# A change to a kernel

A Trainium2 kernel in raw Bass for eight cores. Each change is traced through the code before it is run; then its result is given, and at the end why.

## The inputs

From the reference program:

~~~python
D_MODEL = 1024
BATCH = 8
SEQ = 2048
DEPTH = 1
DEC_BATCH = 16
DEC_SEQ = 2048
MIX_WIDTH = D_MODEL
RET_WIDTH = MIX_WIDTH // 2
SSM_WIDTH = MIX_WIDTH - RET_WIDTH
RET_HEADS = 4
RET_HEAD_DIM = RET_WIDTH // RET_HEADS
RET_CHUNK = 128
ROPE_BASE = 10000.0
SSM_GROUP = 16
SSM_GROUPS = SSM_WIDTH // SSM_GROUP
SSM_STATE = 64
DT_MIN = 1e-3
DT_MAX = 1e-1
D_FF = 2816
CONV_WIDTH = 3
EPS = 1e-6
IN_WIDTH = 4 * RET_WIDTH + SSM_WIDTH
def setup_inputs(seed: int = 0) -> dict:
    key = jax.random.key(seed)
    ks = jax.random.split(key, 24)
    f32 = jnp.float32
    nrm = lambda k, s, sc: jax.random.normal(k, s, f32) * sc
    n_idx = jnp.arange(SSM_STATE, dtype=f32)
    sdir = (DEPTH, 2, SSM_GROUPS)
    return {
        "x_prompt": jax.random.normal(ks[0], (BATCH, SEQ, D_MODEL), f32),
        "x_sample": jax.random.normal(ks[1], (DEC_BATCH, DEC_SEQ, D_MODEL), f32),
        "norm_mix": 1.0 + nrm(ks[2], (DEPTH, D_MODEL), 0.02),
        "w_in": nrm(ks[3], (DEPTH, D_MODEL, IN_WIDTH), D_MODEL ** -0.5),
        "ret_gn_gain": 1.0 + nrm(ks[4], (DEPTH, RET_WIDTH), 0.02),
        "s5_lambda_re": -0.5 + nrm(ks[5], sdir + (SSM_STATE,), 0.01),
        "s5_lambda_im": math.pi * n_idx + nrm(ks[6], sdir + (SSM_STATE,), 0.01),
        "s5_log_dt": jax.random.uniform(ks[7], sdir, f32, math.log(DT_MIN), math.log(DT_MAX)),
        "s5_B_re": nrm(ks[8], sdir + (SSM_STATE, SSM_GROUP), (2 * SSM_GROUP) ** -0.5),
        "s5_B_im": nrm(ks[9], sdir + (SSM_STATE, SSM_GROUP), (2 * SSM_GROUP) ** -0.5),
        "s5_C_re": nrm(ks[10], sdir + (SSM_GROUP, SSM_STATE), SSM_STATE ** -0.5),
        "s5_C_im": nrm(ks[11], sdir + (SSM_GROUP, SSM_STATE), SSM_STATE ** -0.5),
        "s5_D": nrm(ks[12], (DEPTH, SSM_WIDTH), 1.0),
        "s5_glu_w": nrm(ks[13], (DEPTH, SSM_WIDTH, SSM_WIDTH), SSM_WIDTH ** -0.5),
        "s5_glu_b": nrm(ks[14], (DEPTH, SSM_WIDTH), 0.01),
        "w_out": nrm(ks[15], (DEPTH, MIX_WIDTH, D_MODEL), MIX_WIDTH ** -0.5),
        "norm_ffn": 1.0 + nrm(ks[16], (DEPTH, D_MODEL), 0.02),
        "w_up": nrm(ks[17], (DEPTH, D_MODEL, 2 * D_FF), D_MODEL ** -0.5),
        "conv_w": nrm(ks[18], (DEPTH, CONV_WIDTH, 2 * D_FF), CONV_WIDTH ** -0.5),
        "conv_b": nrm(ks[19], (DEPTH, 2 * D_FF), 0.01),
        "w_down": nrm(ks[20], (DEPTH, D_FF, D_MODEL), D_FF ** -0.5),
        "norm_final": 1.0 + nrm(ks[21], (D_MODEL,), 0.02),
    }
~~~

## The kernel

This version passes the check below. Parts that the changes do not touch are left out, as marked.

~~~python
import math
import contextlib
import numpy as np
import concourse.bass as bass
import concourse.mybir as mybir
from concourse.alu_op_type import AluOpType as ALU
from concourse.bass_utils import run_bass_kernel_spmd
F32 = mybir.dt.float32
BF16 = mybir.dt.bfloat16
AF = mybir.ActivationFunctionType
EPS = 1e-6
L = 2048
DM = 1024
NSEQ = 3
NCORES = 8
DFF = 2816
NCT = 22
LN_G = [math.log(1.0 - 2.0 ** (-5.0 - h)) for h in range(4)]
G256 = [math.exp(256.0 * lg) for lg in LN_G]
LNSC = math.log(128.0 ** -0.5)
TWO_PI = 2.0 * math.pi
MAGIC = 12582912.0
SIN_SCALE = 6.283185
WIN_COLS = 3584
WIN = 410
WINDOWS = [(a, min(a + WIN, L)) for a in range(0, L, WIN)]
GROUPS = [(0, 1), (2, 3), (4,)]
TILES = [range(0, 6), range(6, 12), range(12, 16)]
RING = 1024
NPAIR = NCT // 2
NWU = 3
SCAN = [("in", j) for j in range(1, 8)] + [("across", j) for j in range(1, 16)] + [("carry", j) for j in range(7)]
SCAN_AT = {(0, 0): range(0, 2), (0, 3): range(2, 3), (0, 6): range(3, 4), (0, 9): range(4, 5), (0, 13): range(5, 6), (0, 17): range(6, 7)}
# ... lines 34 to 36 left out
FS_AT = {(3, 12): 0, (3, 14): 1, (3, 16): 2, (3, 18): 3, (4, 2): 4, (4, 3): 5, (4, 4): 6, (4, 5): 7}
class Sig:
    def __init__(self, nc, st, name, counts, step=1):
        self.sem = st.enter_context(nc.semaphore(name))
        self.name = name
        self.step = step
        self.n = 0
        self.old = counts.get(name)
        self.now = {}
        counts[name] = self.now
    def __call__(self, *key):
        self.n += self.step
        self.now[key] = self.n
        return self.sem, self.step
    def __getitem__(self, key):
        if not isinstance(key, tuple):
            key = (key,)
        if self.old is None:
            return self.sem, 1
        return self.sem, self.old[key]
class Mem:
    def __init__(self, big, cap):
        self.big = big
        self.cap = cap
        self.top = 0
        self.hw = 0
    def alloc(self, nbytes, dt=BF16, pattern=None, **kw):
        nbytes = (nbytes + 63) // 64 * 64
        off = self.top
        self.top += nbytes
        self.hw = max(self.hw, self.top)
        assert self.top <= self.cap, ("SBUF overflow", self.top, self.cap)
        ap = self.big[:, off // 2:(off + nbytes) // 2]
        if dt is F32:
            ap = ap.bitcast(F32)
        if pattern is not None:
            ap = ap.rearrange(pattern, **kw)
        return ap
def emit(nc, counts):
    def din(name, shape, dt=F32):
        return nc.dram_tensor(name, list(shape), dt, kind="ExternalInput").ap()
    x_d = din("x", [NSEQ, L, DM])
    y_d = nc.dram_tensor("y", [NSEQ, L, DM], F32, kind="ExternalOutput").ap()
# ... lines 80 to 99 left out
    wI = nc.dram_tensor("wI_s", [128, 8 * WIN_COLS], BF16).ap()
    wG = nc.dram_tensor("wG_s", [512, 512], BF16).ap()
    wO = nc.dram_tensor("wO_s", [DM, DM], BF16).ap()
    wU = nc.dram_tensor("wU_s", [128, NPAIR * 4096], BF16).ap()
    wD = nc.dram_tensor("wD_s", [DFF, DM], BF16).ap()
    x1_d = nc.dram_tensor("x1_s", [NSEQ, L, DM], F32).ap()
    s5taps = nc.dram_tensor("s5taps_s", [16, 32 * 496], BF16).ap()
    s5sum = nc.dram_tensor("s5sum_s", [128, 16384], BF16).ap()
    s5far = nc.dram_tensor("s5far_s", [128, 16384], BF16).ap()
    CAP = 207 * 1024
    with contextlib.ExitStack() as st:
        big = st.enter_context(nc.sbuf_tensor("big", [128, CAP // 2], BF16))
        ph = [st.enter_context(nc.psum_tensor("ph%d" % i, [128, 1024], F32)) for i in range(4)]
        M = Mem(big, CAP)
        def sig(name, step=1):
            return Sig(nc, st, name, counts, step)
        def pbf(i):
            return ph[i // 2][:, i % 2 * 512:(i % 2 + 1) * 512]
        def pbb(i):
            return pbf(i).bitcast(BF16)
        H0, H1 = slice(0, 64), slice(64, 128)
        ident = M.alloc(256)
# ... lines 122 to 124 left out
        COS = M.alloc(4096)
        SINS = M.alloc(4096)
        Dm = M.alloc(4 * 384 * 4, F32, "p (h n) -> p h n", h=4)
        XI = M.alloc(4096, F32, "p (h n) -> p h n", h=4)
        ZFB = M.alloc(64, F32)
# ... lines 130 to 135 left out
        MPB = M.alloc(9 * 256, F32, "p (q r g) -> p q r g", q=9, r=2)
        stat = M.alloc(6 * 16 * 4, F32, "p (a i) -> p a i", a=6)
        MBASE = M.top
        def at(kb, nbytes, dt=BF16, pattern=None, **kw):
            M.top = MBASE + int(kb * 1024)
            return M.alloc(nbytes, dt, pattern, **kw)
        CE, CLSC, CMH = 0, 1, 2
# ... lines 143 to 165 left out
        EB = [M.alloc(2048, F32, "p (g t) -> p g t", g=32) for _ in range(2)]
        EC = [M.alloc(2048, F32, "p (g t) -> p g t", g=32) for _ in range(2)]
# ... lines 168 to 182 left out
        FB = [M.alloc(8192, BF16, "p (r m) -> p r m", r=2) for _ in range(2)]
        FC = [M.alloc(16384, F32, "p (r m) -> p r m", r=2) for _ in range(2)]
# ... lines 185 to 188 left out
        V = at(32, 16384, BF16, "p (i c) -> p i c", i=16)
# ... lines 190 to 192 left out
        UJ = at(48, 16384, BF16, "p (k g m) -> p k g m", k=2, g=32)
# ... lines 194 to 196 left out
        NX = 4
# ... lines 198 to 220 left out
        on = [M.alloc(2048, F32) for _ in range(2)]
        Fs = at(80, 16384, BF16, "p (m j) -> p m j", m=64)
        WFr = [at(96 + 16 * i, 16384, BF16, "p (g m) -> p g m", g=32) for i in range(2)]
        WX = at(48, 32 * 384 * 2, BF16, "p (g m) -> p g m", g=32)
        YJ = at(128.5, 16384, BF16, "p (t c) -> p t c", t=16)
# ... lines 226 to 230 left out
        hbs2 = [at(132 + 2 * i, 2048) for i in range(2)]
# ... lines 232 to 235 left out
        wdn = at(44, NCT * 2048, BF16, "p (c n) -> p c n", c=NCT)
        h2T = at(88, 32768, BF16, "p (k t) -> p k t", k=8)
        wup = [at(kb, 8192, BF16, "p (k v n) -> p k v n", k=8, v=2) for kb in (152.5, 132.5, 140.5)]
# ... lines 239 to 250 left out
        cv_o, cv_up, cv_dn, cv_g = sig("cv_o", 16), sig("cv_up", 16), sig("cv_dn", 16), sig("cv_g", 16)
# ... lines 252 to 260 left out
        p_grp, a_gs, v_r, g_rot, g_qf, g_qb = sig("p_grp"), sig("a_gs"), sig("v_r"), sig("g_rot"), sig("g_qf"), sig("g_qb")
        p_trk, a_K, p_kv, v_R, a_Rbf = sig("p_trk"), sig("a_K"), sig("p_kv"), sig("v_R"), sig("a_Rbf")
        p_sc, v_Sm, p_o, a_sq, p_mean = sig("p_sc"), sig("v_Sm"), sig("p_o"), sig("a_sq"), sig("p_mean")
        a_oln, a_ors, v_on, g_mixr, v_scan = sig("a_oln"), sig("a_ors"), sig("v_on"), sig("g_mixr"), sig("v_scan")
        g_fz, a_Fs, l_wx, l_wf = sig("g_fz"), sig("a_Fs"), sig("l_wx", 16), [sig("l_wf%d" % i, 16) for i in range(2)]
        p_y, a_YJ, v_YJ, p_try, a_yg = sig("p_y"), sig("a_YJ"), sig("v_YJ"), sig("p_try"), sig("a_yg")
        l_gluw, p_glu, a_gt, g_mixs, v_mixs = sig("l_gluw", 16), sig("p_glu"), sig("a_gt"), sig("g_mixs"), sig("v_mixs")
        l_wo, l_nf, l_xr = sig("l_wo", 16), sig("l_nf", 16), [sig("l_xr%d" % i, 16) for i in range(2)]
        p_op, v_x1, a_ss2, g_rs2, v_hb2 = sig("p_op"), sig("v_x1"), sig("a_ss2"), sig("g_rs2"), sig("v_hb2")
        p_tr2, a_h2T, st_x1 = sig("p_tr2"), sig("a_h2T"), [sig("st_x1%d" % i, 16) for i in range(3)]
        l_wup, l_wdn, l_nfb = [sig("l_wup%d" % i, 16) for i in range(NWU)], sig("l_wdn", 16), sig("l_nfb", 16)
        p_z, a_z, v_c1, v_c2 = sig("p_z"), sig("a_z"), sig("v_c1"), sig("v_c2")
        a_gl, g_aT, p_dn, v_x2, l_x1 = sig("a_gl"), sig("g_aT"), sig("p_dn"), sig("v_x2"), [sig("l_x1%d" % i, 16) for i in range(3)]
        a_ss3, g_rs3, v_yo, st_y = sig("a_ss3"), sig("g_rs3"), sig("v_yo"), [sig("st_y%d" % i, 16) for i in range(2)]
        UNIT_V, UNIT_U = 20480, 24576
        def unit_q(which, h):
            return (which * 4 + h) * 2048
        def unit_g(h):
            return 16384 + h * 1024
        def wI_unit(off, ncols):
            return wI[:, off:off + 8 * ncols].rearrange("p (k c) -> p k c", k=8)
        def w_in_cols(c0, ncols):
            return w_in_d.rearrange("(k p) c -> p k c", p=128)[:, :, c0:c0 + ncols]
        def done_by(a, v, n):
            return a if n % 2 == 0 else v
# ... lines 286 to 349 left out
        def sp_heads(sync, s):
            for h in range(1, 4):
                load_head(sync, s, h, "g")
                load_head(sync, s, h, "k")
                load_head(sync, s, h, "q")
# ... lines 355 to 368 left out
            sync.wait_ge(*p_try[s, 3, 1])
            sync.dma_start(out=nffnb, in_=nffn_d.partition_broadcast(128)).then_inc(*l_nf(s))
        def sp_outproj(sync, s):
            for i in range(17):
                if i < 16:
                    if i >= 2:
                        sync.wait_ge(*v_x1[s, i - 2, 1])
                    sync.dma_start(out=xt2[i % 2], in_=x_d[s, i * 128:(i + 1) * 128, :]).then_inc(*l_xr[i % 2](s, i))
                if i == 2:
                    if s == 0:
                        sync.wait_ge(*cv_dn[0])
                    sync.wait_ge(*v_mixs[s, 14])
                    sync.wait_ge(*g_mixs[s, 15])
                    sync.dma_start(out=wdn, in_=wD.rearrange("(c p) n -> p c n", p=128)).then_inc(*l_wdn(s))
                if i >= 1:
                    sync.wait_ge(*v_x1[s, i - 1, 1])
                    sync.dma_start(out=x1_d[s, (i - 1) * 128:i * 128, :], in_=x1[(i - 1) % 3]).then_inc(*st_x1[(i - 1) % 3](s, i - 1))
        def sp_ffn(sync, s):
            sync.wait_ge(*v_hb2[s, 15])
            sync.wait_ge(*p_tr2[s, 15])
            if s == 0:
                sync.wait_ge(*cv_up[NPAIR - 1, 1])
            def load_wup(gi, cp):
                n = gi * NPAIR + cp
                if n >= NWU:
                    pg, pc = divmod(n - NWU, NPAIR)
                    sync.wait_ge(*p_z[s, GROUPS[pg][-1], pc * 2 + 1, 1])
                sync.dma_start(out=wup[n % NWU].rearrange("p k v n -> p (k v n)"), in_=wU[:, cp * 4096:(cp + 1) * 4096]).then_inc(*l_wup[n % NWU](s, n))
            def load_x1(i):
                if i >= 3:
                    sync.wait_ge(*v_yo[s, i - 3])
                else:
                    sync.wait_ge(*st_x1[15 % 3][s, 15])
                    sync.wait_ge(*st_x1[14 % 3][s, 14])
                    sync.wait_ge(*st_x1[13 % 3][s, 13])
                sync.dma_start(out=x1[i % 3], in_=x1_d[s, i * 128:(i + 1) * 128, :]).then_inc(*l_x1[i % 3](s, i))
            def store_y(gi):
                for i in TILES[gi]:
                    sync.wait_ge(*v_yo[s, i])
                    sync.dma_start(out=y_d[s, i * 128:(i + 1) * 128, :], in_=yo[i % 2]).then_inc(*st_y[i % 2](s, i))
                    if i + 3 < 16:
                        load_x1(i + 3)
            for gi in range(len(GROUPS)):
                for cp in range(NWU):
                    load_wup(gi, cp)
                if gi == 0:
                    for i in range(3):
                        load_x1(i)
                    sync.dma_start(out=nfbc, in_=nfin_d.partition_broadcast(128)).then_inc(*l_nfb(s))
                else:
                    store_y(gi - 1)
                for cp in range(NWU, NPAIR):
                    load_wup(gi, cp)
            store_y(len(GROUPS) - 1)
        def pool_program(gpsimd):
            for k, v in cvals.items():
                gpsimd.memset(cst[:, k:k + 1], float(v)).then_inc(*c_cst(k))
            gpsimd.memset(identf, 0.0).then_inc(*c_pool("id0"))
            gpsimd.wait_ge(*c_pool["id0"])
            gpsimd.affine_select(out=identf, in_=identf, pattern=[[-1, 128]], compare_op=ALU.not_equal, fill=1.0, base=0,
                                 channel_multiplier=1).then_inc(*c_pool("identf"))
            gpsimd.memset(onesm, 1.0 / 128.0).then_inc(*c_pool("onesm"))
            gpsimd.iota(out=pidx[:, 0:1], pattern=[[0, 1]], base=0, channel_multiplier=1, allow_small_or_imprecise_dtypes=True).then_inc(*c_pool("pidx"))
            gpsimd.iota(out=lidx, pattern=[[1, 2048]], base=0, channel_multiplier=0, allow_small_or_imprecise_dtypes=True).then_inc(*c_pool("lidx"))
            gpsimd.iota(out=nd, pattern=[[1, 384]], base=-128, channel_multiplier=-1, allow_small_or_imprecise_dtypes=True).then_inc(*c_pool("nd"))
            gpsimd.iota(out=nidx, pattern=[[1, 256]], base=0, channel_multiplier=0, allow_small_or_imprecise_dtypes=True).then_inc(*c_pool("nidx"))
            gpsimd.dma_start(out=wI_unit(UNIT_V, 512), in_=w_in_cols(2560, 512)).then_inc(*cv_v(0))
            gpsimd.dma_start(out=wI_unit(UNIT_U, 512), in_=w_in_cols(3072, 512)).then_inc(*cv_u(0))
            for h in range(4):
                gpsimd.dma_start(out=wI_unit(unit_g(h), 128), in_=w_in_cols(2048 + h * 128, 128)).then_inc(*cv_h[h](0))
                gpsimd.dma_start(out=wI_unit(unit_q(1, h), 256), in_=w_in_cols(1024 + h * 256, 256)).then_inc(*cv_h[h](1))
                gpsimd.dma_start(out=wI_unit(unit_q(0, h), 256), in_=w_in_cols(h * 256, 256)).then_inc(*cv_h[h](2))
            gpsimd.wait_ge(*c_dve["pw"])
            for ri, PW in enumerate((PWr, PWi)):
                gpsimd.tensor_copy(out=EB[ri][H0, :, :], in_=PW[H0, 15::-1, :].rearrange("p q g -> p g q")).then_inc(*c_et("B", ri, 0))
                gpsimd.tensor_copy(out=EB[ri][H1, :, :], in_=PW[H1, 0:16, :].rearrange("p q g -> p g q")).then_inc(*c_et("B", ri, 1))
            for ri, PW in enumerate((PWr, PWi)):
                gpsimd.tensor_copy(out=EC[ri][H0, :, :], in_=PW[H0, 1:17, :].rearrange("p q g -> p g q")).then_inc(*c_et("C", ri, 0))
                gpsimd.tensor_copy(out=EC[ri][H1, :, :], in_=PW[H1, 16:0:-1, :].rearrange("p q g -> p g q")).then_inc(*c_et("C", ri, 1))
            for q in range(4):
                gpsimd.wait_ge(*a_sT[q, 3])
                gpsimd.dma_start(out=s5sum[:, q * 4096:(q + 1) * 4096], in_=stgB[q % 2]).then_inc(*st_sum[q % 2](q))
            gpsimd.dma_start(out=wO, in_=w_out_d).then_inc(*cv_o(0))
            gpsimd.dma_start(out=wG, in_=glu_w_d).then_inc(*cv_g(0))
            far_v = s5far.rearrange("p (r q m) -> p r q m", r=2, q=4)
            for q in range(4):
                gpsimd.wait_ge(*a_far[q, 1])
                gpsimd.dma_start(out=far_v[:, :, q, :], in_=stgC[q % 2]).then_inc(*st_far[q % 2](q))
            gpsimd.wait_ge(*a_tap[31])
            gpsimd.dma_start(out=s5taps, in_=taps[0:16, :, :].rearrange("p g m -> p (g m)")).then_inc(*st_tap(0))
            for s in range(NSEQ):
                for i in range(16):
                    rstd(gpsimd, a_ss[s, i], g_rs(s, i), 0, i)
                pool_heads(gpsimd, s)
                pool_glu(gpsimd, s)
                for i in range(16):
                    rstd(gpsimd, a_ss2[s, i], g_rs2(s, i), 2, i)
                pool_ffn(gpsimd, s)
        def rstd(gpsimd, squares, done, a, i):
            gpsimd.wait_ge(*squares)
            gpsimd.tensor_single_scalar(out=stat[:, a, i:i + 1], in_=stat[:, a, i:i + 1], scalar=EPS, op=ALU.add).then_inc(*g_eps(a, g_eps.n))
            gpsimd.wait_ge(g_eps.sem, g_eps.n)
            gpsimd.tensor_tensor(out=stat[:, a + 1, i:i + 1], in0=stat[:, a, i:i + 1], in1=cst[:, CMH:CMH + 1], op=ALU.pow).then_inc(*done)
        def convert_wup(gpsimd, cp, vg):
            dst = wU[:, cp * 4096:(cp + 1) * 4096].rearrange("p (k v n) -> p k v n", k=8, v=2)[:, :, vg, :]
            src = w_up_d.rearrange("(k p) n -> p k n", p=128)[:, :, vg * DFF + cp * 256:vg * DFF + (cp + 1) * 256]
            gpsimd.dma_start(out=dst, in_=src).then_inc(*cv_up(cp, vg))
        def pool_heads(gpsimd, s):
            for hh in range(5):
# ... lines 478 to 508 left out
        def pool_glu(gpsimd, s):
# ... lines 510 to 516 left out
            if s == 0:
                for c in range(2):
                    gpsimd.dma_start(out=wD[c * 1408:(c + 1) * 1408, :], in_=w_down_d[c * 1408:(c + 1) * 1408, :]).then_inc(*cv_dn(c - 1))
            for n in range(1, 16, 2):
                tb, ct = divmod(n, 4)
# ... lines 522 to 524 left out
        def pool_ffn(gpsimd, s):
            for gi, grp in enumerate(GROUPS):
                if gi > 0:
                    for i in TILES[gi - 1]:
                        rstd(gpsimd, a_ss3[s, i], g_rs3(s, i), 4, i)
                    gpsimd.wait_ge(*p_dn[s, TILES[gi - 1][-1]])
                for k, (c, w) in enumerate((c, w) for c in range(NCT) for w in grp):
                    a, b = WINDOWS[w]
# ... lines 533 to 535 left out
                    if cut < b:
                        inst = gpsimd.tensor_tensor(out=aT[:, c, 0:b - cut], in0=glb[k % 2][:, cut - a:b - a], in1=acc[k % 2][0][:, cut - a:b - a], op=ALU.mult)
                    inst.then_inc(*g_aT(s, w, c))
            for i in TILES[-1]:
                rstd(gpsimd, a_ss3[s, i], g_rs3(s, i), 4, i)
        def act_program(scalar):
            act_setup(scalar)
            for s in range(NSEQ):
                act_norm(scalar, s)
                act_u(scalar, s)
                act_heads(scalar, s)
                act_s5out(scalar, s)
                act_outproj(scalar, s)
                act_ffn(scalar, s)
        def act_setup(scalar):
# ... lines 551 to 565 left out
            for k in ("sin", "cos"):
                scalar.wait_ge(*c_dve[k + "_arg"])
                scalar.activation(out=ta if k == "sin" else tb_, in_=ta if k == "sin" else tb_, func=AF.Sin, scale=SIN_SCALE).then_inc(*c_act(k))
            for q in range(4):
                for b in range(4):
                    scalar.wait_ge(*p_sT[q, b])
                    if q >= 2 and b == 0:
                        scalar.wait_ge(*st_sum[q % 2][q - 2])
                    scalar.activation(out=stgB[q % 2][:, b * 1024:(b + 1) * 1024], in_=pbb(b), func=AF.Copy).then_inc(*a_sT(q, b))
            for q in range(4):
                for r in range(2):
                    scalar.wait_ge(*c_dve["C", q, r])
                    if q >= 2 and r == 0:
                        scalar.wait_ge(*st_far[q % 2][q - 2])
                    scalar.activation(out=stgC[q % 2][:, r, :], in_=FC[q % 2][:, r, :], func=AF.Copy).then_inc(*a_far(q, r))
                for gl in range(8):
                    g = q * 8 + gl
                    scalar.wait_ge(*p_tap[g])
                    scalar.activation(out=taps[0:16, g, :], in_=pbf(4 + g % 4)[0:16, 0:496], func=AF.Copy).then_inc(*a_tap(g))
        def act_norm(scalar, s):
            for i in range(18):
# ... lines 587 to 591 left out
                if i >= 2 and i % 2 == 0:
                    t = i - 2
                    scalar.wait_ge(*p_tr[s, t])
                    scalar.activation(out=hT[:, :, t * 128:(t + 1) * 128], in_=pbb(t % 2).rearrange("p (k t) -> p k t", k=8), func=AF.Copy).then_inc(*a_hT(s, t))
                if i >= 3 and i % 2 == 1:
                    t = i - 3
                    scalar.wait_ge(*p_v[s, t])
                    scalar.activation(out=V[:, t, :], in_=pbf(2 + t % 2), func=AF.Copy).then_inc(*a_V(s, t))
        def act_u(scalar, s):
            for t in range(0, 16, 2):
                scalar.wait_ge(*p_u[s, t])
                scalar.activation(out=UJ[:, t // 8, :, (t % 8) * 16:(t % 8 + 1) * 16], in_=pbf(4 + t % 4).rearrange("p (g c) -> p g c", g=32), func=AF.Copy).then_inc(*a_UJ(s, t))
                if t >= 10:
                    act_ub(scalar, s, t - 10)
# ... lines 606 to 609 left out
            for b in range(16):
                scalar.wait_ge(*p_sum[s, b])
                scalar.activation(out=Sxj[H0, :, b * 2:b * 2 + 2, :].rearrange("p r g j -> p g r j"), in_=pbf(4 + b % 4)[H0, :].rearrange("p (g r j) -> p g r j", g=2, r=2), func=AF.Copy).then_inc(*a_Sx(s, b))
        def act_ub(scalar, s, m):
            kh, g8 = divmod(m, 4)
            scalar.wait_ge(*p_tru[s, m, 0])
            scalar.activation(out=Ub[:, kh, g8 * 8:g8 * 8 + 4, :].rearrange("p g j -> p (g j)"), in_=pbf(m % 2 * 2), func=AF.Copy).then_inc(*a_Ub(s, m))
        def act_heads(scalar, s):
            for hh in range(5):
                for n in range(20):
                    if hh < 4 and n < 4:
                        scalar.wait_ge(*p_grp[s, hh, n])
                        scalar.activation(out=mixT[:, hh, n * 512:(n + 1) * 512], in_=pbf((hh * 20 + n) % 4), func=AF.Silu).then_inc(*a_gs(s, hh, n))
                    if hh > 0:
                        act_ret(scalar, s, hh - 1, n)
                    if (hh, n) in FS_AT:
                        act_fs(scalar, s, FS_AT[hh, n])
        def act_ret(scalar, s, h, n):
# ... lines 628 to 634 left out
            if 2 <= n < 9:
                r = n - 2
                scalar.wait_ge(*v_R[s, h, r])
                scalar.activation(out=Rbf[:, r, :, :].rearrange("p a e -> p (a e)"), in_=R32, func=AF.Copy).then_inc(*a_Rbf(s, h, r))
            if n in (11, 13, 15, 17):
                b4 = (n - 11) // 2
# ... lines 641 to 652 left out
        def act_fs(scalar, s, m):
            if m == 0:
                scalar.wait_ge(*v_scan[s, len(SCAN) - 1, 3])
            if m == 4:
                scalar.wait_ge(*p_grp[s, 3, 19])
            rows = slice(m // 2 * 16, m // 2 * 16 + 16)
            if m % 2 == 0:
                scalar.activation(out=Fs[H0, rows, 16:128], in_=Sxm[H0, rows, 0:112], func=AF.Copy).then_inc(*a_Fs(s, m, 0))
                scalar.activation(out=Fs[H0, rows, 1:16], in_=Sxm[H0, rows, 112:127], func=AF.Copy).then_inc(*a_Fs(s, m))
            else:
                scalar.activation(out=Fs[H1, rows, 0:112], in_=Sxm[H1, rows, 111::-1], func=AF.Copy).then_inc(*a_Fs(s, m, 0))
                scalar.activation(out=Fs[H1, rows, 112:127], in_=Sxm[H1, rows, 126:111:-1], func=AF.Copy).then_inc(*a_Fs(s, m))
        def act_s5out(scalar, s):
            for ct in range(5):
                for m in range(4):
                    if ct < 4 and m % 2 == 0:
                        n = ct * 4 + m
                        scalar.wait_ge(*p_y[s, n])
                        scalar.activation(out=YJ[:, :, n * 32:(n + 1) * 32].rearrange("p t (g c) -> p g t c", g=2),
                                          in_=pbf(n % 4).rearrange("p (g t c) -> p g t c", g=2, t=16), func=AF.Copy).then_inc(*a_YJ(s, n))
                    if ct > 0 and m >= 2:
                        th = m - 2
                        scalar.wait_ge(*p_try[s, ct - 1, th])
                        scalar.activation(out=yg[:, ct - 1, :].rearrange("p (j t) -> p j t", t=16)[:, :, th * 8:(th + 1) * 8],
                                          in_=ph[2 + th][:].rearrange("p (t j) -> p j t", t=8), func=AF.Gelu_apprx_tanh).then_inc(*a_yg(s, ct - 1, th))
            for n in range(16):
                ct = n % 4
                scalar.wait_ge(*p_glu[s, n])
                if n >= 4:
                    scalar.wait_ge(*(g_mixs if n % 2 else v_mixs)[s, n - 4])
                scalar.activation(out=gt[n % 4], in_=pbf(n % 4), func=AF.Sigmoid, bias=glub[:, ct:ct + 1]).then_inc(*a_gt(s, n))
        def act_outproj(scalar, s):
            for i in range(18):
                if i < 16:
                    scalar.wait_ge(*v_x1[s, i, 1])
                    if i > 0:
                        scalar.wait_ge(*a_ss2[s, i - 1])
                    scalar.activation(out=junk2, in_=x1[i % 3], func=AF.Square, scale=1.0 / 32.0, accum_out=stat[:, 2, i:i + 1]).then_inc(*a_ss2(s, i))
                if i >= 2:
                    t = i - 2
                    scalar.wait_ge(*p_tr2[s, t])
                    scalar.activation(out=h2T[:, :, t * 128:(t + 1) * 128], in_=pbb(4 + t % 2).rearrange("p (k t) -> p k t", k=8), func=AF.Copy).then_inc(*a_h2T(s, t))
        def act_ffn(scalar, s):
            if s == 0:
                scalar.wait_ge(*l_small["cw"][0])
                scalar.wait_ge(*l_small["cb"][0])
            def gelu(gi, k):
                grp = GROUPS[gi]
                c, w = k // len(grp), grp[k % len(grp)]
                a, b = WINDOWS[w]
                scalar.wait_ge(*v_c2[s, w, c, 1])
                if gi > 0 or k >= 2:
                    pg, pk = (gi, k - 2) if k >= 2 else (gi - 1, NCT * len(GROUPS[gi - 1]) - 2 + k)
                    scalar.wait_ge(*g_aT[s, GROUPS[pg][pk % len(GROUPS[pg])], pk // len(GROUPS[pg])])
                scalar.activation(out=glb[k % 2][:, 0:b - a], in_=acc[k % 2][1][:, 0:b - a], func=AF.Gelu_apprx_tanh).then_inc(*a_gl(s, w, c))
            def squares(gi):
                for i in TILES[gi]:
                    scalar.wait_ge(*v_x2[s, i])
                    if i > 0:
                        scalar.wait_ge(*a_ss3[s, i - 1])
                    scalar.activation(out=junk3, in_=x1[i % 3], func=AF.Square, scale=1.0 / 32.0, accum_out=stat[:, 4, i:i + 1]).then_inc(*a_ss3(s, i))
            for gi, grp in enumerate(GROUPS):
                for k, (c, w) in enumerate((c, w) for c in range(NCT) for w in grp):
                    a, b = WINDOWS[w]
                    off = 1 if a > 0 else 0
                    for vg in range(2):
                        ch = vg * NCT + c
                        scalar.wait_ge(*p_z[s, w, c, vg])
                        if vg == 0 and (gi > 0 or k >= 2):
                            pg, pk = (gi, k - 2) if k >= 2 else (gi - 1, NCT * len(GROUPS[gi - 1]) - 2 + k)
                            scalar.wait_ge(*g_aT[s, GROUPS[pg][pk % len(GROUPS[pg])], pk // len(GROUPS[pg])])
                        scalar.activation(out=acc[k % 2][vg][:, 0:b - a], in_=pbf((k % 2) * 2 + vg)[:, off:off + b - a], func=AF.Identity,
                                          scale=cw[:, ch, 1:2], bias=cb[:, ch:ch + 1]).then_inc(*a_z(s, w, c, vg))
                    if k > 0:
                        gelu(gi, k - 1)
                    if k == 1 and gi > 0:
                        squares(gi - 1)
                gelu(gi, NCT * len(grp) - 1)
            squares(len(GROUPS) - 1)
        def dve_program(vector):
            dve_rope_tables(vector)
            dve_s5_tables(vector)
            dve_s5_weights(vector)
            for s in range(NSEQ):
                dve_norm(vector, s)
                dve_u(vector, s)
                dve_heads(vector, s)
                dve_s5out(vector, s)
                dve_outproj(vector, s)
                dve_ffn(vector, s)
        def chained(vector, inst, *key):
            key = key or (c_dve.n,)
            inst.then_inc(*c_dve(*key))
            vector.wait_ge(c_dve.sem, c_dve.n)
# ... lines 747 to 749 left out
            chained(vector, ops.tensor_copy(out=ident, in_=identf), "ident")
# ... lines 751 to 764 left out
        def dve_rope_last(vector):
            ops = vector
            vector.wait_ge(*c_act["sin"])
            chained(vector, ops.tensor_scalar(out=SINS, in0=ta, scalar1=sgn[:, 0:1], scalar2=None, op0=ALU.mult))
            vector.wait_ge(*c_act["cos"])
            chained(vector, ops.tensor_copy(out=COS, in_=tb_), "rope")
        def dve_s5_tables(vector):
            ops = vector
            def tt(out, in0, in1, op, *key):
                chained(vector, ops.tensor_tensor(out=out, in0=in0, in1=in1, op=op), *key)
            def ts(out, in_, scalar, op):
                chained(vector, ops.tensor_single_scalar(out=out, in_=in_, scalar=scalar, op=op))
            def stt(out, in0, scalar, in1, op0, op1):
                chained(vector, ops.scalar_tensor_tensor(out=out, in0=in0, scalar=scalar, in1=in1, op0=op0, op1=op1))
            lr, li, dt, t0, t1, t2 = (sm[n] for n in ("lr", "li", "dt", "t0", "t1", "t2"))
            AR, AI = sm["AR"], sm["AI"]
# ... lines 781 to 811 left out
            def cmul(orr, oii, ar, ai, br, bi):
                k = ar.shape[1]
                bb, ib = br.unsqueeze(1).to_broadcast([128, k, 32]), bi.unsqueeze(1).to_broadcast([128, k, 32])
                tt(cA[:, 0:k, :], ar, bb, ALU.mult)
                tt(cB[:, 0:k, :], ai, ib, ALU.mult)
                tt(orr, cA[:, 0:k, :], cB[:, 0:k, :], ALU.subtract)
                tt(cA[:, 0:k, :], ar, ib, ALU.mult)
                tt(cB[:, 0:k, :], ai, bb, ALU.mult)
                tt(oii, cA[:, 0:k, :], cB[:, 0:k, :], ALU.add)
# ... lines 821 to 825 left out
            AR, AI = PWr[:, 1, :], PWi[:, 1, :]
# ... lines 827 to 847 left out
            def tt(out, in0, in1, op, *key):
                chained(vector, ops.tensor_tensor(out=out, in0=in0, in1=in1, op=op), *key)
            def bc_g(ap):
                return ap[:, 0:32].unsqueeze(2).to_broadcast([128, 32, 16])
            def v4(ap):
                return ap.rearrange("p (g t c) -> p g t c", g=8, t=16)
            def bX(ap, q):
                return ap[:, q * 8:(q + 1) * 8, :].unsqueeze(2).to_broadcast([128, 8, 16, 16])
            def bE(ap, q):
                return ap[:, q * 8:(q + 1) * 8, :].unsqueeze(3).to_broadcast([128, 8, 16, 16])
# ... lines 858 to 925 left out
        def dve_ub(vector, s, m):
            kh, g8 = divmod(m, 4)
            vector.wait_ge(*p_tru[s, m, 1])
            vector.tensor_copy(out=Ub[:, kh, g8 * 8 + 4:g8 * 8 + 8, :].rearrange("p g j -> p (g j)"), in_=pbf(m % 2 * 2 + 1)).then_inc(*v_Ub(s, m))
# ... lines 930 to 942 left out
        def dve_rot(vector, s, h, n):
            tb, part = divmod((n - 4) % 8, 2)
            ui = (n - 4) // 2
            dst, table = (r1, COS) if part == 0 else (r2, SINS)
            vector.wait_ge(*p_grp[s, h, n])
            if part == 0 and ui >= 2:
                vector.wait_ge(*g_rot[s, h, 1 - (ui - 2) // 4, (ui - 2) % 4])
            if part == 0 and ui < 2 and h > 0:
                vector.wait_ge(*g_rot[s, h - 1, 0, 2 + ui])
            vector.tensor_tensor(out=dst[ui % 2], in0=pbf((h * 20 + n) % 4), in1=table[:, tb * 512:(tb + 1) * 512], op=ALU.mult).then_inc(*v_r(s, h, n))
# ... lines 953 to 1002 left out
        def dve_s5out(vector, s):
            for n in range(1, 16, 2):
                vector.wait_ge(*p_y[s, n])
                vector.tensor_copy(out=YJ[:, :, n * 32:(n + 1) * 32].rearrange("p t (g c) -> p g t c", g=2),
                                   in_=pbf(n % 4).rearrange("p (g t c) -> p g t c", g=2, t=16)).then_inc(*v_YJ(s, n))
            for n in range(0, 16, 2):
                tb, ct = divmod(n, 4)
                tsl = slice(tb * 512, (tb + 1) * 512)
                vector.wait_ge(*a_gt[s, n])
                vector.tensor_tensor(out=mixT[:, 4 + ct, tsl], in0=gt[n % 4], in1=yg[:, ct, tsl], op=ALU.mult).then_inc(*v_mixs(s, n))
        def dve_outproj(vector, s):
            for i in range(17):
                if i < 16:
                    b = i % 2
                    if i >= 3:
                        vector.wait_ge(*st_x1[i % 3][s, i - 3])
                    for hf in range(2):
                        hsl = slice(hf * 512, (hf + 1) * 512)
                        vector.wait_ge(*p_op[s, i, hf])
                        vector.wait_ge(*l_xr[b][s, i])
                        vector.tensor_tensor(out=x1[i % 3][:, hsl], in0=pbf(b * 2 + hf), in1=xt2[b][:, hsl], op=ALU.add).then_inc(*v_x1(s, i, hf))
                if i > 0:
                    t = i - 1
                    if t == 0:
                        vector.wait_ge(*l_nf[s])
                    vector.wait_ge(*g_rs2[s, t])
                    if t >= 2:
                        vector.wait_ge(*p_tr2[s, t - 2])
                    vector.scalar_tensor_tensor(out=hbs2[t % 2], in0=x1[t % 3], scalar=stat[:, 3, t:t + 1], in1=nffnb, op0=ALU.mult, op1=ALU.mult).then_inc(*v_hb2(s, t))
        def dve_ffn(vector, s):
            if s == 0:
                vector.wait_ge(*l_small["cw"][0])
            def finish(gi):
                if gi == 0:
                    vector.wait_ge(*l_nfb[s])
                for i in TILES[gi]:
                    vector.wait_ge(*p_dn[s, i])
                    vector.wait_ge(*l_x1[i % 3][s, i])
                    for hf in range(2):
                        hsl = slice(hf * 512, (hf + 1) * 512)
                        inst = vector.tensor_tensor(out=x1[i % 3][:, hsl], in0=pbf(4 + (i % 2) * 2 + hf), in1=x1[i % 3][:, hsl], op=ALU.add)
                    inst.then_inc(*v_x2(s, i))
                    vector.wait_ge(*g_rs3[s, i])
                    if i >= 2:
                        vector.wait_ge(*st_y[i % 2][s, i - 2])
                    vector.scalar_tensor_tensor(out=yo[i % 2], in0=x1[i % 3], scalar=stat[:, 5, i:i + 1], in1=nfbc, op0=ALU.mult, op1=ALU.mult).then_inc(*v_yo(s, i))
            for gi, grp in enumerate(GROUPS):
                for k, (c, w) in enumerate((c, w) for c in range(NCT) for w in grp):
                    a, b = WINDOWS[w]
                    n = b - a
                    lo = 1 if a == 0 else 0
                    hi_ = n - 1 if b == L else n
                    off = 1 if a > 0 else 0
                    for vg in range(2):
                        A_ = acc[k % 2][vg]
                        vector.wait_ge(*a_z[s, w, c, vg])
                        vector.scalar_tensor_tensor(out=A_[:, lo:n], in0=pbf((k % 2) * 2 + vg)[:, off + lo - 1:off + n - 1], scalar=cw[:, vg * NCT + c, 0:1],
                                                    in1=A_[:, lo:n], op0=ALU.mult, op1=ALU.add).then_inc(*v_c1(s, w, c, vg))
                    for vg in range(2):
                        A_ = acc[k % 2][vg]
                        vector.wait_ge(*v_c1[s, w, c, vg])
                        vector.scalar_tensor_tensor(out=A_[:, 0:hi_], in0=pbf((k % 2) * 2 + vg)[:, off + 1:off + 1 + hi_], scalar=cw[:, vg * NCT + c, 2:3],
                                                    in1=A_[:, 0:hi_], op0=ALU.mult, op1=ALU.add).then_inc(*v_c2(s, w, c, vg))
                    if k == 1 and gi > 0:
                        finish(gi - 1)
            finish(len(GROUPS) - 1)
        def pe_program(tensor):
            pe_setup(tensor)
            for s in range(NSEQ):
                pe_norm(tensor, s)
                pe_u(tensor, s)
                pe_heads(tensor, s)
                pe_s5out(tensor, s)
                pe_outproj(tensor, s)
                pe_ffn(tensor, s)
        def pe_setup(tensor):
# ... lines 1079 to 1089 left out
            for g in range(32):
# ... lines 1091 to 1101 left out
                tensor.matmul(out[:, 240:256], lhsT=BBi[:, g, :], rhs=Cn_[:, g, :], start=False, stop=False)
                tensor.matmul(out[:, 240:256], lhsT=identf[0:16, 0:16], rhs=diagD[0:16, g, :], start=False, stop=True).then_inc(*p_tap(g))
        def pe_norm(tensor, s):
            if s > 0:
# ... lines 1106 to 1172 left out
        def pe_heads(tensor, s):
            tensor.wait_ge(*a_V[s, 14])
            tensor.wait_ge(*v_V[s, 15])
            for hh in range(5):
                for n in range(20):
                    if hh < 4:
                        pe_group(tensor, s, hh, n)
                    if hh > 0:
                        pe_ret(tensor, s, hh - 1, n)
# ... lines 1182 to 1199 left out
        def pe_ret(tensor, s, h, n):
# ... lines 1201 to 1252 left out
            if n in (13, 15, 17, 19):
# ... lines 1254 to 1257 left out
                else:
                    tensor.wait_ge(*v_R[s, h, 6])
                tensor.matmul(pbf(4), lhsT=onesm, rhs=sq[b4 % 2], start=True, stop=True).then_inc(*p_mean(s, h, b4))
        def pe_s5out(tensor, s):
            tensor.wait_ge(*v_r[s, 3, 19])
# ... lines 1263 to 1305 left out
        def pe_outproj(tensor, s):
# ... lines 1307 to 1309 left out
            for i in range(18):
                if i < 16:
                    b = i % 2
                    if i % 4 == 0:
                        tensor.wait_ge(*v_mixs[s, i + 2])
                        tensor.wait_ge(*g_mixs[s, i + 3])
                    for hf in range(2):
                        if i >= 2:
                            tensor.wait_ge(*v_x1[s, i - 2, hf])
                        for kt in range(8):
                            inst = tensor.matmul(pbf(b * 2 + hf), lhsT=mixT[:, kt, i * 128:(i + 1) * 128], rhs=wo[:, kt, hf * 512:(hf + 1) * 512], start=kt == 0, stop=kt == 7)
                        inst.then_inc(*p_op(s, i, hf))
                if i >= 2:
                    t = i - 2
                    tensor.wait_ge(*v_hb2[s, t])
                    if t >= 2:
                        tensor.wait_ge(*a_h2T[s, t - 2])
                    for kt in range(8):
                        inst = tensor.transpose(out=pbb(4 + t % 2)[:, kt * 128:(kt + 1) * 128], in_=hbs2[t % 2][:, kt * 128:(kt + 1) * 128], identity=ident)
                    inst.then_inc(*p_tr2(s, t))
        def pe_ffn(tensor, s):
            tensor.wait_ge(*a_h2T[s, 15])
            def down(gi):
                for i in TILES[gi]:
                    if i == 0:
                        tensor.wait_ge(*l_wdn[s])
                    if i >= 2:
                        tensor.wait_ge(*v_x2[s, i - 2])
                    if i == TILES[gi][0]:
                        tensor.wait_ge(*g_aT[s, GROUPS[gi][-1], NCT - 1])
                    p = (i * 128) % RING
                    for c in range(NCT):
                        for hf in range(2):
                            inst = tensor.matmul(pbf(4 + (i % 2) * 2 + hf), lhsT=aT[:, c, p:p + 128], rhs=wdn[:, c, hf * 512:(hf + 1) * 512], start=c == 0, stop=c == NCT - 1)
                    inst.then_inc(*p_dn(s, i))
            for gi, grp in enumerate(GROUPS):
                for k, (c, w) in enumerate((c, w) for c in range(NCT) for w in grp):
                    a, b = WINDOWS[w]
                    z0, z1 = max(a - 1, 0), min(b + 1, L)
                    n = gi * NPAIR + c // 2
                    if w == grp[0] and c % 2 == 0:
                        tensor.wait_ge(*l_wup[n % NWU][s, n])
                    for vg in range(2):
                        if gi > 0 or k >= 2:
                            pg, pk = (gi, k - 2) if k >= 2 else (gi - 1, NCT * len(GROUPS[gi - 1]) - 2 + k)
                            tensor.wait_ge(*v_c2[s, GROUPS[pg][pk % len(GROUPS[pg])], pk // len(GROUPS[pg]), vg])
                        for kt in range(8):
                            inst = tensor.matmul(pbf((k % 2) * 2 + vg)[:, 0:z1 - z0], lhsT=wup[n % NWU][:, kt, vg, (c % 2) * 128:(c % 2 + 1) * 128],
                                                 rhs=h2T[:, kt, z0:z1], start=kt == 0, stop=kt == 7)
                        inst.then_inc(*p_z(s, w, c, vg))
                    if k == 1 and gi > 0:
                        down(gi - 1)
            down(len(GROUPS) - 1)
# ... lines 1363 to 1368 left out
def build_program():
    counts = {}
    emit(bass.Bass("TRN2", target_bir_lowering=False), counts)
    nc = bass.Bass("TRN2", target_bir_lowering=False)
    emit(nc, dict(counts))
    return nc
def _prep_weights(inp):
# ... lines 1376 to 1378 left out
    def swap(w):
        w4 = w.reshape(DM, 4, 2, 64)
        return np.ascontiguousarray(w4[:, :, ::-1, :]).reshape(DM, 512)
    def inter(w):
        a = w.reshape(DM, 4, 1, 128)
        b = swap(w).reshape(DM, 4, 1, 128)
        return np.concatenate([a, b], axis=2).reshape(DM, 1024)
    w_in_a = np.ascontiguousarray(np.concatenate([inter(q), inter(k), g, v, u], axis=1))
    def col(vec, n):
        return np.ascontiguousarray(np.asarray(vec, f).reshape(n, 128).T)
# ... lines 1389 to 1391 left out
    def st2(a):
        return np.ascontiguousarray(a.transpose(0, 2, 1).reshape(128, 32))
# ... lines 1394 to 1398 left out
    def b2(B):
        return np.ascontiguousarray(B.transpose(0, 2, 1, 3).reshape(128, 512))
    def c2(C):
        return np.ascontiguousarray(C.transpose(0, 3, 1, 2).reshape(128, 512))
    dsk = np.asarray(inp["s5_D"], f)[0]
    drep = np.ascontiguousarray(np.tile(dsk.reshape(32, 16).T, (8, 1)))
# ... lines 1405 to 1424 left out
_CACHE = {}
# ... lines 1426 to 1442 left out
~~~

## The check

Each version is built for the chip and then run in the instruction-level simulator with its race detector on. The run must end, and the outputs must be finite and agree with the reference within bounds. A version can fail by a data race, a semaphore race, a deadlock, NaN or inf, wrong values, a read of memory that it has not written, or a refusal by the build. The simulator fills memory that was never written with NaN and refuses most reads of bytes that still belong to an earlier tile. The race detector takes semaphore waits and drains, with what follows from them, as order. Queue order serves between TensorE's matmuls and transposes, except in the row-tile case below; on another engine it does not order a compute instruction's write after an earlier compute instruction's read, whatever the distance. It also counts as data races, when nothing orders them, two engines on one PSUM bank and 32-partition quadrant, reads included; two matmuls from different row tiles of one tiling mode into one bank and quadrant; and two Pool instructions in which different Q7 cores both read or both write the same 16 partitions, the cores being counted from each operand's start partition. A wait on an engine's compute instruction covers its earlier compute instructions. Most reads of SBUF or PSUM bytes last written under another tensor's name are refused, padding included.

## Change 1, to the kernel above

~~~diff
--- before.py
+++ after.py
@@ -267,7 +267,7 @@
         l_gluw, p_glu, a_gt, g_mixs, v_mixs = sig("l_gluw", 16), sig("p_glu"), sig("a_gt"), sig("g_mixs"), sig("v_mixs")
         l_wo, l_nf, l_xr = sig("l_wo", 16), sig("l_nf", 16), [sig("l_xr%d" % i, 16) for i in range(2)]
         p_op, v_x1, a_ss2, g_rs2, v_hb2 = sig("p_op"), sig("v_x1"), sig("a_ss2"), sig("g_rs2"), sig("v_hb2")
-        p_tr2, a_h2T, st_x1 = sig("p_tr2"), sig("a_h2T"), [sig("st_x1%d" % i, 16) for i in range(3)]
+        l_h2T, st_x1 = sig("l_h2T", 16), [sig("st_x1%d" % i, 16) for i in range(3)]
         l_wup, l_wdn, l_nfb = [sig("l_wup%d" % i, 16) for i in range(NWU)], sig("l_wdn", 16), sig("l_nfb", 16)
         p_z, a_z, v_c1, v_c2 = sig("p_z"), sig("a_z"), sig("v_c1"), sig("v_c2")
         a_gl, g_aT, p_dn, v_x2, l_x1 = sig("a_gl"), sig("g_aT"), sig("p_dn"), sig("v_x2"), [sig("l_x1%d" % i, 16) for i in range(3)]
@@ -375,25 +375,28 @@
                         sync.wait_ge(*v_x1[s, i - 2, 1])
                     sync.dma_start(out=xt2[i % 2], in_=x_d[s, i * 128:(i + 1) * 128, :]).then_inc(*l_xr[i % 2](s, i))
                 if i == 2:
-                    if s == 0:
-                        sync.wait_ge(*cv_dn[0])
                     sync.wait_ge(*v_mixs[s, 14])
                     sync.wait_ge(*g_mixs[s, 15])
-                    sync.dma_start(out=wdn, in_=wD.rearrange("(c p) n -> p c n", p=128)).then_inc(*l_wdn(s))
+                    load_wup(sync, s, 0, 0)
+                if i >= 2:
+                    transpose_h2(sync, s, i - 2)
                 if i >= 1:
                     sync.wait_ge(*v_x1[s, i - 1, 1])
                     sync.dma_start(out=x1_d[s, (i - 1) * 128:i * 128, :], in_=x1[(i - 1) % 3]).then_inc(*st_x1[(i - 1) % 3](s, i - 1))
+        def transpose_h2(sync, s, t):
+            sync.wait_ge(*v_hb2[s, t])
+            for kt in range(8):
+                sync.dma_start(out=h2T[:, kt, t * 128:(t + 1) * 128], in_=hbs2[t % 2][:, kt * 128:(kt + 1) * 128], transpose=True).then_inc(*l_h2T(s, t, kt))
+        def load_wup(sync, s, gi, cp):
+            n = gi * NPAIR + cp
+            if n >= NWU:
+                pg, pc = divmod(n - NWU, NPAIR)
+                sync.wait_ge(*p_z[s, GROUPS[pg][-1], pc * 2 + 1, 1])
+            elif s == 0 and n == 0:
+                sync.wait_ge(*cv_up[NPAIR - 1, 1])
+            sync.dma_start(out=wup[n % NWU].rearrange("p k v n -> p (k v n)"), in_=wU[:, cp * 4096:(cp + 1) * 4096]).then_inc(*l_wup[n % NWU](s, n))
         def sp_ffn(sync, s):
-            sync.wait_ge(*v_hb2[s, 15])
-            sync.wait_ge(*p_tr2[s, 15])
-            if s == 0:
-                sync.wait_ge(*cv_up[NPAIR - 1, 1])
-            def load_wup(gi, cp):
-                n = gi * NPAIR + cp
-                if n >= NWU:
-                    pg, pc = divmod(n - NWU, NPAIR)
-                    sync.wait_ge(*p_z[s, GROUPS[pg][-1], pc * 2 + 1, 1])
-                sync.dma_start(out=wup[n % NWU].rearrange("p k v n -> p (k v n)"), in_=wU[:, cp * 4096:(cp + 1) * 4096]).then_inc(*l_wup[n % NWU](s, n))
+            transpose_h2(sync, s, 15)
             def load_x1(i):
                 if i >= 3:
                     sync.wait_ge(*v_yo[s, i - 3])
@@ -409,16 +412,19 @@
                     if i + 3 < 16:
                         load_x1(i + 3)
             for gi in range(len(GROUPS)):
-                for cp in range(NWU):
-                    load_wup(gi, cp)
+                for cp in range(1 if gi == 0 else 0, NWU):
+                    load_wup(sync, s, gi, cp)
                 if gi == 0:
+                    if s == 0:
+                        sync.wait_ge(*cv_dn[0])
+                    sync.dma_start(out=wdn, in_=wD.rearrange("(c p) n -> p c n", p=128)).then_inc(*l_wdn(s))
                     for i in range(3):
                         load_x1(i)
                     sync.dma_start(out=nfbc, in_=nfin_d.partition_broadcast(128)).then_inc(*l_nfb(s))
                 else:
                     store_y(gi - 1)
                 for cp in range(NWU, NPAIR):
-                    load_wup(gi, cp)
+                    load_wup(sync, s, gi, cp)
             store_y(len(GROUPS) - 1)
         def pool_program(gpsimd):
             for k, v in cvals.items():
@@ -682,16 +688,12 @@
                     scalar.wait_ge(*(g_mixs if n % 2 else v_mixs)[s, n - 4])
                 scalar.activation(out=gt[n % 4], in_=pbf(n % 4), func=AF.Sigmoid, bias=glub[:, ct:ct + 1]).then_inc(*a_gt(s, n))
         def act_outproj(scalar, s):
-            for i in range(18):
+            for i in range(16):
                 if i < 16:
                     scalar.wait_ge(*v_x1[s, i, 1])
                     if i > 0:
                         scalar.wait_ge(*a_ss2[s, i - 1])
                     scalar.activation(out=junk2, in_=x1[i % 3], func=AF.Square, scale=1.0 / 32.0, accum_out=stat[:, 2, i:i + 1]).then_inc(*a_ss2(s, i))
-                if i >= 2:
-                    t = i - 2
-                    scalar.wait_ge(*p_tr2[s, t])
-                    scalar.activation(out=h2T[:, :, t * 128:(t + 1) * 128], in_=pbb(4 + t % 2).rearrange("p (k t) -> p k t", k=8), func=AF.Copy).then_inc(*a_h2T(s, t))
         def act_ffn(scalar, s):
             if s == 0:
                 scalar.wait_ge(*l_small["cw"][0])
@@ -1027,7 +1029,7 @@
                         vector.wait_ge(*l_nf[s])
                     vector.wait_ge(*g_rs2[s, t])
                     if t >= 2:
-                        vector.wait_ge(*p_tr2[s, t - 2])
+                        vector.wait_ge(*l_h2T[s, t - 2, 7])
                     vector.scalar_tensor_tensor(out=hbs2[t % 2], in0=x1[t % 3], scalar=stat[:, 3, t:t + 1], in1=nffnb, op0=ALU.mult, op1=ALU.mult).then_inc(*v_hb2(s, t))
         def dve_ffn(vector, s):
             if s == 0:
@@ -1319,26 +1321,18 @@
                         for kt in range(8):
                             inst = tensor.matmul(pbf(b * 2 + hf), lhsT=mixT[:, kt, i * 128:(i + 1) * 128], rhs=wo[:, kt, hf * 512:(hf + 1) * 512], start=kt == 0, stop=kt == 7)
                         inst.then_inc(*p_op(s, i, hf))
-                if i >= 2:
-                    t = i - 2
-                    tensor.wait_ge(*v_hb2[s, t])
-                    if t >= 2:
-                        tensor.wait_ge(*a_h2T[s, t - 2])
-                    for kt in range(8):
-                        inst = tensor.transpose(out=pbb(4 + t % 2)[:, kt * 128:(kt + 1) * 128], in_=hbs2[t % 2][:, kt * 128:(kt + 1) * 128], identity=ident)
-                    inst.then_inc(*p_tr2(s, t))
         def pe_ffn(tensor, s):
-            tensor.wait_ge(*a_h2T[s, 15])
+            tensor.wait_ge(*l_h2T[s, 15, 7])
             def down(gi):
                 for i in TILES[gi]:
                     if i == 0:
                         tensor.wait_ge(*l_wdn[s])
                     if i >= 2:
                         tensor.wait_ge(*v_x2[s, i - 2])
-                    if i == TILES[gi][0]:
-                        tensor.wait_ge(*g_aT[s, GROUPS[gi][-1], NCT - 1])
                     p = (i * 128) % RING
                     for c in range(NCT):
+                        if i == TILES[gi][0]:
+                            tensor.wait_ge(*g_aT[s, GROUPS[gi][-1], c])
                         for hf in range(2):
                             inst = tensor.matmul(pbf(4 + (i % 2) * 2 + hf), lhsT=aT[:, c, p:p + 128], rhs=wdn[:, c, hf * 512:(hf + 1) * 512], start=c == 0, stop=c == NCT - 1)
                     inst.then_inc(*p_dn(s, i))
~~~

### Trace

1. The hunks, in order.
 - Signals: `p_tr2`, `a_h2T` go; one `l_h2T`, step 16, arrives.
 - `sp_outproj`: the `wdn` load leaves i == 2, `load_wup(sync, s, 0, 0)` takes its place, and `transpose_h2(sync, s, i - 2)` is added for i >= 2.
 - `transpose_h2`: eight SP DMA transposes from `hbs2[t % 2]` into `h2T`.
 - `load_wup`: moved out, with the `cv_up` wait inside for s == 0, n == 0.
 - `sp_ffn`: waits on `v_hb2[s, 15]` and `p_tr2[s, 15]` go; `transpose_h2(sync, s, 15)` comes; cp starts at 1 in group 0; `wdn` is loaded here.
 - `act_outproj`: 16 trips, no PSUM copy.
 - `dve_outproj`: the reuse wait of `hbs2` becomes `l_h2T[s, t - 2, 7]`.
 - `pe_outproj`: transposes into `pbb(4)`, `pbb(5)` go.
 - `pe_ffn`: first wait becomes `l_h2T[s, 15, 7]`; `g_aT` is awaited per c.

2. Legality of the transposes. Source `hbs2[t % 2][:, kt * 128:(kt + 1) * 128]` and destination `h2T[:, kt, t * 128:(t + 1) * 128]` are both [128, 128] BF16 in SBUF. The Trainium skill's DMA page asks for a 2-byte dtype, an SBUF destination, partitions in multiples of 16, 32-byte alignment and an HWDGE issuer. Steps are 256 bytes, the bases are whole KiB above `MBASE`, itself a sum of sizes that `Mem.alloc` rounds to 64 bytes, and SP issues. Partition c of the result is column kt*128 + c of the source, as the PE transpose gave. All transposes printed use one stream, SP. Legal on these points.

3. Can the queues deadlock? SP trip 2 loads xt2 tile 2 after `v_x1[s, 0, 1]`, then waits for `v_mixs`, `g_mixs`, `cv_up`, then `v_hb2[s, 0]`, then stores x1 tile 1. DVE trip 1 does x1 tile 1, then hb2 tile 0, needing tile 1 of xt2 (loaded in SP trip 1) and `g_rs2[s, 0]`. At trip i, DVE reaches hb2(i-2) in its trip i-1, needing `st_x1` of i-4 (SP trip i-3) and `l_h2T[s, i - 4, 7]` (SP trip i-2). At the end, hb2(15) needs the transposes of 13, issued in SP trip 15. No cycle shows; the printed Pool conversions do not depend on SP trip 2, though `pool_heads` is partly left out.

4. The early `wup[0]` load. It covers 152.5 to 160.5 KiB. `hbs2` covers 132 to 136, `h2T` 88 to 120, `wdn` 44 to 88. The load follows `v_mixs[s, 14]` and `g_mixs[s, 15]`, which end the GLU reads. Lines 226 to 230 and 232 to 235 are left out, so an unseen tenant of that range cannot be judged.

5. Values of `l_h2T`. In sample 0, `l_h2T(0, t, kt)` records 16*(8t + kt + 1): tile 0 ends at 128, tile 1 at 256, tile 15 at 2048. PE waits for 2048 before `pe_ffn`. No increment beyond 2048 can occur then, since sample 1's transposes come later behind `pe_ffn` work. The full total means all 128 transposes landed, so that wait is exact. It also implies `v_hb2[0, 15]`, hence the last DVE read of `pbf(2)`, `pbf(3)` by x1 tile 15. PE's first FFN writes are ordered.

6. Is the DVE wait equally exact? DVE: `vector.wait_ge(*l_h2T[s, t - 2, 7])`, then `scalar_tensor_tensor(out=hbs2[t % 2], ...)`.
 - t = 2 waits for 128, to overwrite `hbs2[0]`, read by tile 0's transposes.
 - SP trip 2 issues tile 0's eight DMAs after `v_hb2[0, 0]`. SP trip 3 issues tile 1's eight after `v_hb2[0, 1]`. Nothing between makes SP wait for `l_h2T` at 128; its waits there are on `v_x1` and `v_hb2`.
 - DVE's hb2(1) has no `l_h2T` wait (t >= 2 is false), so tile 1's transposes can be issued with tile 0's in flight.
 - DVE waits for hb2(2) only after `g_rs2[0, 2]`, and tile 1's transposes may already be running.
 So up to sixteen transposes share the semaphore while a wait asks for 128. Increments from tile 1 can fill in for missing ones of tile 0. The DMA page warns of exactly this: completion is not FIFO per issuing engine, and two DMAs in flight on one semaphore can satisfy a wait before the earlier one landed. One semaphore per slot, as `l_xr[i % 2]` and `st_x1[i % 3]` have, is absent here.
 - Middle trip, t = 8: wait for 896, tile 7's transposes (897 to 1024) possibly in flight. Last, t = 15: wait for 1792 (tile 13), tile 14 possibly in flight. Same fault at every trip.
 This is a wait different increments can meet, first at t = 2 of sample 0.

7. The removed wait in `sp_ffn`. Formerly `p_tr2[s, 15]` preceded every `wup` load. Now `transpose_h2(sync, s, 15)` only issues, then `load_wup(sync, s, 0, 1)` follows with n = 1 < NWU and no wait. `wup[1]` covers 132.5 to 140.5 KiB; `hbs2[1]`, read by tile 15's transposes, covers 134 to 136, and `hbs2[0]` of tile 14 covers 132 to 134. Could queue order serve? The same page says nothing orders DMAs across the 16 engines, and placing both on one queue is no substitute for a semaphore. The load can overwrite bytes still being read: an unordered pair, but later than step 6.

8. Remaining places. `load_x1` keeps the three `st_x1` waits. `wdn` still follows the GLU waits of trip 2, and `down` waits for `l_wdn[s]`. In `down`, `g_aT[s, GROUPS[gi][-1], c]` at the first tile covers each c: Pool runs c outermost and w within, so the last window's product follows the others of that c; the first tile's loop covers all 22 chunks for later tiles. `h2T` rewrites in the next sample follow through the chain from its FFN. ACT's shortened loop leaves `a_ss2` intact.

9. Weighing. Two faults stand. The shared `l_h2T` lets DVE's wait for 128 be met by tile 1's increments, from tile index 2 of the first sample; the `wup[1]` load over `hbs2` races only after the sixteenth tile. The first is met earlier, and its nature is a semaphore that different increments can satisfy. The forecast is a failure by semaphore race, with a data race as the alternative should same-queue DMA increments count as ordered.

Verdict before the run: it fails with a semaphore race (chance of passing: 4 in 100).

### Result

The version failed with a semaphore race.

~~~text
SemaphoreRace: DVE (I-9196) waits for semaphore $213 l_h2T >= 1792, which can be met by SP (I-326) (incremented it to 1680), SP (I-327) (incremented it to 1696), SP (I-328) (incremented it to 1712), SP (I-329) (incremented it to 1728), SP (I-330) (incremented it to 1744), SP (I-331) (incremented it to 1760), SP (I-332) (incremented it to 1776), SP (I-333) (incremented it to 1792) and also by SP (I-327) (incremented it to 1696), SP (I-328) (incremented it to 1712), SP (I-329) (incremented it to 1728), SP (I-330) (incremented it to 1744), SP (I-331) (incremented it to 1760), SP (I-332) (incremented it to 1776), SP (I-333) (incremented it to 1792), SP (I-337) (incremented it to 1808): on hardware the wait may pass after either.
~~~

## Trying a fix

Step 6 found this fault. The message shows its last case, t = 15: DVE's wait for 1792 counts tile 13's SP increments 1680 to 1792, but tile 14's first, I-337 (1808), can stand in for I-326. Step 7's unordered `wup[1]` load needs its own wait.

~~~diff
--- before.py
+++ after.py
@@ -268,5 +268,5 @@
         l_wo, l_nf, l_xr = sig("l_wo", 16), sig("l_nf", 16), [sig("l_xr%d" % i, 16) for i in range(2)]
         p_op, v_x1, a_ss2, g_rs2, v_hb2 = sig("p_op"), sig("v_x1"), sig("a_ss2"), sig("g_rs2"), sig("v_hb2")
-        l_h2T, st_x1 = sig("l_h2T", 16), [sig("st_x1%d" % i, 16) for i in range(3)]
+        l_h2T, st_x1 = [sig("l_h2T%d" % i, 16) for i in range(2)], [sig("st_x1%d" % i, 16) for i in range(3)]
         l_wup, l_wdn, l_nfb = [sig("l_wup%d" % i, 16) for i in range(NWU)], sig("l_wdn", 16), sig("l_nfb", 16)
         p_z, a_z, v_c1, v_c2 = sig("p_z"), sig("a_z"), sig("v_c1"), sig("v_c2")
@@ -387,5 +387,5 @@
             sync.wait_ge(*v_hb2[s, t])
             for kt in range(8):
-                sync.dma_start(out=h2T[:, kt, t * 128:(t + 1) * 128], in_=hbs2[t % 2][:, kt * 128:(kt + 1) * 128], transpose=True).then_inc(*l_h2T(s, t, kt))
+                sync.dma_start(out=h2T[:, kt, t * 128:(t + 1) * 128], in_=hbs2[t % 2][:, kt * 128:(kt + 1) * 128], transpose=True).then_inc(*l_h2T[t % 2](s, t, kt))
         def load_wup(sync, s, gi, cp):
             n = gi * NPAIR + cp
@@ -398,4 +398,6 @@
         def sp_ffn(sync, s):
             transpose_h2(sync, s, 15)
+            sync.wait_ge(*l_h2T[0][s, 14, 7])
+            sync.wait_ge(*l_h2T[1][s, 15, 7])
             def load_x1(i):
                 if i >= 3:
@@ -1030,5 +1032,5 @@
                     vector.wait_ge(*g_rs2[s, t])
                     if t >= 2:
-                        vector.wait_ge(*l_h2T[s, t - 2, 7])
+                        vector.wait_ge(*l_h2T[t % 2][s, t - 2, 7])
                     vector.scalar_tensor_tensor(out=hbs2[t % 2], in0=x1[t % 3], scalar=stat[:, 3, t:t + 1], in1=nffnb, op0=ALU.mult, op1=ALU.mult).then_inc(*v_hb2(s, t))
         def dve_ffn(vector, s):
@@ -1323,5 +1325,6 @@
                         inst.then_inc(*p_op(s, i, hf))
         def pe_ffn(tensor, s):
-            tensor.wait_ge(*l_h2T[s, 15, 7])
+            tensor.wait_ge(*l_h2T[0][s, 14, 7])
+            tensor.wait_ge(*l_h2T[1][s, 15, 7])
             def down(gi):
                 for i in TILES[gi]:
~~~

Each parity now counts alone: the transposes of tile t + 2 follow `v_hb2[s, t + 2]`, which follows DVE's wait for tile t, so no later increment can fill a count. SP waits for tiles 14 and 15 before `wup[1]` covers `hbs2`, and PE waits for both totals. The semaphore total equals that of the passing kernel, and no wait cycle shows. The main risk is an unseen tenant under the early `wup[0]` load, in left-out lines. Chance of passing: 85 in 100.

The patched version passed the check.

The pass confirms that the patched version clears the check; it was not run on a chip. The patch cures the fault: each wait now names the whole of what can be outstanding on its semaphore. The SP wait closes step 7's overwrite, though no run tested that hunk alone. Its place gives up some overlap: the loads of `wup[2]` and `wdn`, clear of `hbs2`, also wait for tiles 14 and 15. The rest of the change stays.

## Why change 1 failed

The deciding rule is in the message and in the Trainium skill's DMA page: completion is not FIFO per issuing engine, and two DMAs in flight on one semaphore can satisfy a wait before the earlier has landed. That page reports stale reads on trn2 from such sharing, so a chip could be harmed. Before the change DVE waited for `p_tr2[s, t - 2]`, the completion of a TensorE transpose, which covers PE's earlier ones. SP's wait for `p_tr2[s, 15]` likewise guarded `hbs2` against the `wup` loads.

The trace in hindsight. Step 6 decided it: sixteen transposes on one semaphore, with no SP wait on `l_h2T` between tiles. Steps 6 and 9 put the fault first at t = 2; the message names the wait at t = 15, which step 6 listed only as the last. Step 6's "Same fault at every trip" is not borne out by the message either. The printed code has one difference that step 6 overlooked: up to t = 14, DVE has waited for `l_xr` of tile t + 1 before hb2(t), and SP issues that 128-partition load after tile t - 2's transposes; no such wait comes between hb2(14) and hb2(15). Whether the detector takes that as order is not shown. The recounts 128, 896, 1792, 2048 hold. Step 7's second fault is sound by the code, but no run showed it; the patched version removes it by waiting for tiles 14 and 15 first. Steps 3 and 4 left doubts on unprinted lines; the patched version's run reports nothing against them.

To carry over. When engine-side copies become DMAs that signal one semaphore, check for each wait on a partial total whether the next batch's increments are ordered after that wait, or after the increments that it counts. If they are ordered after neither, give each buffer slot in flight its own semaphore, or let the issuer wait for the earlier batch before it issues the next.
